# A change to a kernel

A Trainium2 kernel in raw Bass. Each change is traced through the code before it is run; then its result is given, and at the end why.

## The inputs

From the reference program:

~~~python
D_MODEL = 1024
BATCH = 1
SEQ = 512
DEPTH = 1
CHUNK = 64
D_MIX = D_MODEL
D_MLSTM = D_MIX // 2
N_MLSTM_HEADS = 4
DH_MLSTM = D_MLSTM // N_MLSTM_HEADS
CONV_W = 4
D_GMLP = D_MIX - D_MLSTM
N_GMLP_GROUPS = 8
DG_GMLP = D_GMLP // N_GMLP_GROUPS
GMLP_BLOCK = 128
D_IN = 4 * D_MLSTM + 2 * N_MLSTM_HEADS + 2 * D_GMLP
N_EXPERT_GROUPS = 4
EXPERTS_PER_GROUP = 8
N_EXPERTS = N_EXPERT_GROUPS * EXPERTS_PER_GROUP
TOP_K = 2
D_FF_EXPERT = 512
MOE_BLOCK = 128
EPS = 1e-6
DEPTH_2 = 2
N_MIXERS = 2
N_HGRN_LAYERS = (DEPTH_2 + 1) // 2
N_ATTN_LAYERS = DEPTH_2 // 2
HGRN_EXPAND = 128
HGRN_HEADS = D_MODEL // HGRN_EXPAND
HGRN_KEY_DIM = HGRN_EXPAND
HGRN_VAL_DIM = D_MODEL // HGRN_HEADS
HGRN_QK_WIDTH = HGRN_HEADS * HGRN_KEY_DIM
HGRN_V_WIDTH = HGRN_HEADS * HGRN_VAL_DIM
HGRN_IN_WIDTH = 2 * HGRN_QK_WIDTH + 2 * HGRN_V_WIDTH
HGRN_CHUNK = 64
ATTN_HEAD_DIM = 128
DILATED_GROUPS = ((128, 1), (512, 4), (2048, 16))
HEADS_PER_GROUP = 4
N_GROUPS = len(DILATED_GROUPS)
def setup_inputs(seed=0):
    out = dict(first_inputs(seed))
    for name, value in second_inputs(seed + 1).items():
        if name != "x":
            out[name + "_2"] = value
    return out
def setup_inputs(seed=0):
    import zlib
    import numpy as np
    out = dict(_drawn_inputs(seed))
    spreads = {}
    factors = {'b_igate': 64.0,
     'g_gmlp_v': 128.384,
     'b_spatial': 200.0,
     'b_router_group': 3.001,
     'b_router_expert': 3.042,
     'norm_mix_2': 3.174,
     'norm_ffn_2': 3.084,
     'hgrn_lb_logits_2': 2.816,
     'hgrn_out_norm_2': 4.092,
     'final_norm_2': 7.119}
    for name, (base, spread) in spreads.items():
        noise = np.random.default_rng([zlib.crc32(name.encode()), seed]).standard_normal(out[name].shape)
        drawn = base * np.exp(spread * noise) if base else spread * noise
        out[name] = __import__('jax').numpy.asarray(drawn.astype(out[name].dtype))
    for name, factor in factors.items():
        out[name] = (out[name] * factor).astype(out[name].dtype)
    return out
~~~

## The kernel

This version passes the check below. Parts that the changes do not touch are left out, as marked.

~~~python
from contextlib import ExitStack
import numpy as np
import concourse.bass as bass
from concourse import mybir
ALU = mybir.AluOpType
ACT = mybir.ActivationFunctionType
AX = mybir.AxisListType
F32 = mybir.dt.float32
F32R = mybir.dt.float32r
I32 = mybir.dt.int32
U32 = mybir.dt.uint32
P = 128
T = 512
TB = T // P
D = 1024
# ... lines 16 to 24 left out
HH = 8
# ... lines 26 to 56 left out
C_COLS, C_N = columns(("ident", P), ("upper", P), ("strict", P), ("ones", P), ("blocks64", P), ("negmask", P),
# ... lines 58 to 61 left out
P3_COLS, P3_N = columns(("n_mix", 2 * KC), ("n_ffn", 2 * KC), ("lb", 3 * KC), ("og", 1), ("fin", D),
# ... lines 63 to 65 left out
        self.sem, self.n, self.per_trip, self.trip, self.start = sem, 0, 0, None, 0
# ... lines 67 to 80 left out
def build(nc, x_in, weights_in, constants_in, phase1_in, phase2_in, phase3_in, out):
    with ExitStack() as ctx:
        def sem(name):
            return ctx.enter_context(nc.semaphore(name))
# ... lines 85 to 92 left out
        at_b = at_a + 24 * T * 4
# ... lines 94 to 96 left out
        def place(name, shape, at, dt=F32):
            return nc.alloc_sbuf_tensor_at(name, [P] + shape, dt, offset=at)
        KB2 = T * 4
# ... lines 100 to 105 left out
        def cols(tile, table, name):
            at, n = table[name]
            return tile[:, at:at + n]
        ident, ones = cols(con, C_COLS, "ident"), cols(con, C_COLS, "ones")
        eps = cols(con, C_COLS, "eps")
# ... lines 111 to 165 left out
        both, row, lift = tiny("both", [TB, NE]), tiny("row", [TB, NE]), tiny("lift", [TB, NE])
# ... lines 167 to 187 left out
        par3 = place("par3", [P3_N], at_par)
        sq = [place(f"sq{n}", [T], at_a2 + n * KB2) for n in range(2)]
        rms = place("rms", [T], at_a2 + 2 * KB2)
        u_tmp = place("u_tmp", [T], at_a2 + 3 * KB2)
        o_hi = place("o_hi", [HH, T], at_b, F32R)
        o_lo = place("o_lo", [HH, T], at_b + 8 * KB2, F32R)
        fx = place("fx", [2, T], at_b + 16 * KB2)
# ... lines 195 to 201 stand in the diff
        q_dec = [place(f"q_dec{n}", [T], at_a2 + (5 + 2 * n) * KB2) for n in range(2)]
        b_exp = place("b_exp", [2], at_x + 352)
        turn = place("turn", [8], at_x + 576)
        lbs = [place(f"lbs{n}", [KC], at_x + 384 + 32 * n) for n in range(6)]
# ... lines 206 to 217 left out
        at_stat = at_par + P3_COLS["levels"][0] * 4
# ... lines 219 to 231 left out
            width = (256, P, P)[g]
            at = h * 1024 if g == 0 else 4096 + (g - 1) * 2048 + h * 512
            return prob[:, at:at + TB * width].rearrange("p (b s) -> p b s", b=TB)
        def group_order(ap, g):
# ... lines 236 to 243 stand in the diff
        def query_part(pool, p, hh, n):
            w = 64 >> n
            pool.wait_ge(lev_exp, p * 14 + (7 * hh + n + 1))
            if n >= 2:
                pool.wait_ge(lev_ready, p * 16 + (8 * hh + n - 1))
            def view(ap):
                return ap.rearrange("p (n t) -> p n t", t=2 * w)[:, :, w:]
            nc.gpsimd.tensor_tensor(view(q_dec[n % 2][:]), view(fx[:, n % 2]), view(qry[:, hh]), ALU.mult).then_inc(q_ready, 1)
        bank = [ctx.enter_context(nc.psum_tensor(f"bank{n}", [P, T], F32)) for n in range(8)]
# ... lines 253 to 289 left out
        proj_ready, f_sig, f_ready, f_log, run_ready = (sem("proj_ready"), sem("f_sig"), sem("f_ready"), sem("f_log"),
                                                        sem("run_ready"))
        q_taken, v_taken, g_taken = sem("q_taken"), sem("v_taken"), sem("g_taken")
        set_up, gap_to_ref, lev_exp, k_ready, q_ready = (sem("set_up"), sem("gap_to_ref"), sem("lev_exp"),
# ... lines 294 to 301 stand in the diff
        order_stored, order_landed, share_arg, share_exp, share_ready = [
            sem(n) for n in ("order_stored", "order_landed", "share_arg", "share_exp", "share_ready")]
        p_ready, p_turned, pt_ready, ao_sum, ao_hi_ready, ao_lo_ready = [
            sem(n) for n in ("p_ready", "p_turned", "pt_ready", "ao_sum", "ao_hi_ready", "ao_lo_ready")]
# ... lines 306 to 309 left out
        def _(sp):
# ... lines 311 to 315 left out
            with sp.Fori(1, STREAM_END // RAW) as i:
                for j in range(RAW):
                    sp.wait_ge(lo_ready, i * RAW + (j + 1 - RAW))
                    sp.dma_start(raw[:, j], weights_in[bass.ds(i * RAW + j, 1)].rearrange("u p n -> p (u n)")) \
# ... lines 320 to 326 left out
        def _(pe):
# ... lines 328 to 395 left out
            for h in range(H1):
# ... lines 397 to 428 left out
                nc.tensor.matmul(bank[6][:], ones, ml_b[:], start=True, stop=True).then_inc(h_ss, 1)
# ... lines 430 to 551 left out
            def norm(k):
                at = norm_bank(k)
                for c in range(KC):
                    pe.wait_ge(n_sq, KC * k + c + 1)
                    nc.tensor.matmul(at[:], ones, sq[c % 2][:], start=c == 0, stop=c == KC - 1).then_inc(n_sum, 1)
# ... lines 557 to 571 left out
            norm(0)
            normed(0)
            pe.wait_ge(set_up, 5)
            with pe.Fori(0, HH // 2) as p:
# ... lines 576 to 581 stand in the diff
                        pe.wait_ge(q_taken, p * 2 + 2)
                    for half in range(2):
                        out_bank = bank[(2 * j + half) % 4]
                        if j == 2:
                            for b in range(2):
                                tokens = slice((2 * half + b) * P, (2 * half + b) * P + P)
                                mm = token_chunk(out_bank[:, b * 256:b * 256 + 256], j % 2, tokens)
# ... lines 589 to 594 stand in the diff
                            pe.wait_ge(k_ready, p * 14 + (7 * hh + n + 1))
                            pe.wait_ge(q_ready, p * 14 + (7 * hh + n + 1))
                        if n >= 2:
                            pe.wait_ge(lev_taken, p * 16 + (8 * hh + n - 1))
                        for b in range(TB):
                            t = slice(b * P, b * P + P)
# ... lines 601 to 623 stand in the diff
            def ffn(l, u0):
                norm(1 + 2 * l)
                normed(1 + 2 * l)
                def unit(n, done, i=None):
# ... lines 628 to 734 left out
        def _(act):
            steps = Count(act_step)
            def chain(instruction):
                act.wait_ge(act_step, steps.mark(instruction))
            def split(n):
# ... lines 740 to 742 left out
                nc.scalar.activation(w_hi[:, n % 2], raw[:, n % RAW], ACT.Copy).then_inc(hi_ready, 1)
            act.wait_ge(x_landed, 16)
            for b in range(TB):
                if b:
                    act.wait_ge(sq_ready, b)
                nc.scalar.activation(junk[:], res[:, b], ACT.Square, accum_out=small[:, 0, b:b + 1]).then_inc(sq_ready, 1)
            act.wait_ge(rms_arg, 1)
            nc.scalar.activation(small[:, 2], small[:, 1], ACT.Sqrt).then_inc(root_ready, 1)
# ... lines 751 to 754 left out
            for c in range(KC):
                act.wait_ge(turned, c + 1)
                nc.scalar.activation(u_hi[:, c], bank[c % 4][:], ACT.Copy,
                                     scale=cols(par1, P1_COLS, "n1g")[:, c:c + 1]).then_inc(u_hi_ready, 1)
            for n in range(N_IN):
                split(n + 1)
                for half in range(2):
                    q = 2 * n + half
                    ready = (in_ready, n + 1) if half == 0 else (unit_used, n + 1)
                    if q < 8:
                        act.wait_ge(in_conv, q + 1)
                        nc.scalar.activation(qk[:, q], qk[:, q], ACT.Silu).then_inc(qk_ready, 1)
# ... lines 767 to 779 left out
                if n == 1:
                    act.wait_ge(soft_arg, 1)
                    chain(nc.scalar.activation(r_e[0:H1, :], r_e[0:H1, :], ACT.Exp))
                    nc.scalar.activation(r_e[0:H1, :], r_e[0:H1, :], ACT.Ln, bias=1.0).then_inc(soft_log, 1)
                if n == 3:
                    act.wait_ge(rows_ready, 1)
                    nc.scalar.activation(e_neg_m[0:H1, :], e_neg_m[0:H1, :], ACT.Exp, scale=-1.0).then_inc(em_ready, 1)
# ... lines 787 to 793 left out
                if n == 7:
                    act.wait_ge(rms_arg, 2)
                    nc.scalar.activation(small[:, 6], small[:, 5], ACT.Sqrt).then_inc(root_ready, 1)
            for h in range(H1):
# ... lines 798 to 802 left out
                nc.scalar.activation(gm_b[:], gm_a[:], ACT.Square).then_inc(gated_sq, 1)
# ... lines 804 to 806 left out
                nc.scalar.activation(gm_b[:], bank[7][:], ACT.Sqrt, scale=1.0 / 64, bias=eps).then_inc(gated_root, 1)
                act.wait_ge(h_ready, h + 1)
                nc.scalar.activation(ml_b[:], ml_a[:], ACT.Square).then_inc(h_sq, 1)
                act.wait_ge(yg_ready, h + 1)
                nc.scalar.activation(u_hi[:, 4 + h], gm_a[:], ACT.Copy).then_inc(yg_hi, 1)
                act.wait_ge(h_ss, h + 1)
                nc.scalar.activation(ml_b[:], bank[6][:], ACT.Sqrt, scale=1.0 / P, bias=eps).then_inc(h_root, 1)
                act.wait_ge(ym_ready, h + 1)
                nc.scalar.activation(u_hi[:, h], ml_a[:], ACT.Copy).then_inc(ym_hi, 1)
# ... lines 816 to 818 left out
            for b in range(TB):
# ... lines 820 to 822 left out
                nc.scalar.activation(y_rows[:, 0], res[:, b], ACT.Square, accum_out=rms2[:, 0, b:b + 1]).then_inc(sq_ready, 1)
            act.wait_ge(rms_arg, 3)
            nc.scalar.activation(rms2[:, 2], rms2[:, 1], ACT.Sqrt).then_inc(root_ready, 1)
# ... lines 826 to 828 left out
            for c in range(KC):
                act.wait_ge(turned, KC + c + 1)
                nc.scalar.activation(u_hi[:, c], bank[c % 4][:], ACT.Copy).then_inc(u_hi_ready, 1)
            act.wait_ge(router_arg, 1)
            nc.scalar.activation(gap[:], gap[:], ACT.Exp).then_inc(router_exp, 1)
            act.wait_ge(router_arg, 2)
            nc.scalar.activation(best[:, 5], best[:, 4], ACT.Exp).then_inc(router_exp, 1)
            def expert_tokens():
                nc.scalar.activation(xe_hi[:, 0:4], bank[0][:].rearrange("p (c t) -> p c t", c=4), ACT.Copy)
                nc.scalar.activation(xe_hi[:, 4:8], bank[1][:].rearrange("p (c t) -> p c t", c=4), ACT.Copy) \
                    .then_inc(xe_hi_ready, 1)
            def split_of(i, c):
                act.wait_ge(raw_landed[c % RAW], i * (16 * 2 * PER_EXPERT // RAW) + 16 * ((U_MOE + c) // RAW + 1))
                act.wait_ge(unit_used, i * (2 * PER_EXPERT) + (U_MOE + c - 3))
                nc.scalar.activation(hi_slot(c), raw[:, c % RAW], ACT.Copy).then_inc(hi_ready, 1)
            def expert_pair(i, last):
                for b in range(2):
# ... lines 846 to 848 left out
                    end = last and b == 1
                    split_of(i, c0 + 4)
                    act.wait_ge(unit_used, u0 + 2)
                    nc.scalar.activation(gate[:], bank[2][:], ACT.Silu).then_inc(silu_ready, 1)
                    split_of(i, c0 + 5)
                    if not end:
# ... lines 855 to 857 left out
                    nc.scalar.activation(hid_hi[:], bank[4][:].rearrange("p (c t) -> p c t", c=4), ACT.Copy)                         .then_inc(hid_hi_ready, 1)
                    act.wait_ge(xe_turned, e + 2)
                    expert_tokens()
                    if not end:
# ... lines 862 to 864 left out
                    nc.scalar.activation(y_rows[:, b, 0:512], bank[5][:], ACT.Copy)
                    nc.scalar.activation(y_rows[:, b, 512:1024], bank[6][:], ACT.Copy).then_inc(y_ready, 1)
                    if not end:
# ... lines 868 to 878 left out
            with act.If(overflowing(act)):
                with act.Fori(0, N_OVER) as v:
                    act.wait_ge(over_products, v * 4 + 1)
                    nc.scalar.activation(over_xe[:, 0:4], bank[0][:].rearrange("p (c t) -> p c t", c=4), ACT.Copy)
                    nc.scalar.activation(over_xe[:, 4:8], bank[1][:].rearrange("p (c t) -> p c t", c=4), ACT.Copy) \
                        .then_inc(over_copies, 1)
                    act.wait_ge(over_products, v * 4 + 2)
                    nc.scalar.activation(gate[:], bank[2][:], ACT.Silu).then_inc(over_copies, 1)
                    act.wait_ge(over_products, v * 4 + 3)
                    nc.scalar.activation(over_hidt[:], bank[4][:].rearrange("p (c t) -> p c t", c=4), ACT.Copy) \
                        .then_inc(over_copies, 1)
                    act.wait_ge(over_products, v * 4 + 4)
                    nc.scalar.activation(y_rows[:, 0, 0:512], bank[5][:], ACT.Copy)
                    nc.scalar.activation(y_rows[:, 0, 512:1024], bank[6][:], ACT.Copy).then_inc(over_copies, 1)
            for b in range(TB):
# ... lines 894 to 896 left out
                nc.scalar.activation(x_rows[:, 0], res[:, b], ACT.Square, accum_out=rms2[:, 4, b:b + 1]).then_inc(sq_ready, 1)
            act.wait_ge(rms_arg, 4)
            nc.scalar.activation(rms2[:, 6], rms2[:, 5], ACT.Sqrt).then_inc(root_ready, 1)
            def norm(k, wait_chunk):
                for c in range(KC):
# ... lines 902 to 904 left out
                    nc.scalar.activation(sq[c % 2][:], hs[:, c], ACT.Square).then_inc(n_sq, 1)
                act.wait_ge(n_sum, KC * k + KC)
                nc.scalar.activation(rms[:], norm_bank(k)[:], ACT.Sqrt, scale=1.0 / D, bias=eps).then_inc(n_root, 1)
                for c in range(KC):
                    act.wait_ge(u_ready, KC * k + c + 1)
                    nc.scalar.activation(u_hi[:, c], u_tmp[:], ACT.Copy).then_inc(u_hi_ready, 1)
            def split_trip(n, i, per):
                act.wait_ge(raw_landed[n % RAW], i * (16 * per // RAW) + 16 * (n // RAW + 1))
                act.wait_ge(unit_used, i * per + (n - 1))
                nc.scalar.activation(w_hi[:, n % 2], raw[:, n % RAW], ACT.Copy).then_inc(hi_ready, 1)
# ... lines 915 to 920 stand in the diff
                act.wait_ge(proj_ready, p * 4 + 1)
                nc.scalar.activation(fx[:, 0], bank[0][:], ACT.Sigmoid).then_inc(f_sig, 1)
                act.wait_ge(unit_used, p * 4 + (U_HG + 1))
                nc.scalar.activation(fx[:, 1], bank[1][:], ACT.Sigmoid).then_inc(f_sig, 1)
                split_trip(U_HG + 2, p, 4)
                for hh in range(2):
                    act.wait_ge(f_ready, p * 2 + (hh + 1))
                    nc.scalar.activation(fx[:, hh], fx[:, hh], ACT.Ln).then_inc(f_log, 1)
# ... lines 929 to 965 stand in the diff
                base = l * FC
                norm(1 + 2 * l, lambda c: act.wait_ge(h_added, 24 * l + c + 1))
                def unit(n, chunk, slot, i=None):
# ... lines 969 to 976 left out
                    nc.scalar.activation(f_gate[s][:], bank[2 * s][:], ACT.Silu).then_inc(f_silu, 1)
                    act.wait_ge(f_prod, at(chunk + 1))
                    dst = hid2_hi[:, slot] if i is None else hid2_hi[:, bass.ds(i * 4 + slot, 1)].rearrange("p c t -> p (c t)")
                    nc.scalar.activation(dst, f_hid[s][:], ACT.Copy).then_inc(f_hi, 1)
# ... lines 981 to 996 left out
            for g in range(3):
                for half in range(2):
# ... lines 999 to 1001 left out
                    for b in range(2):
                        nc.scalar.activation(vals[:, g, 2 * b:2 * b + 2, half * 256:half * 256 + 256],
                                             bank[b][:].rearrange("p (b c) -> p b c", b=2), ACT.Copy).then_inc(v_ready, 1)
                for pair in range(2):
                    for kind in range(2):
                        split(U_QKV + 6 * g + 2 + 2 * pair + kind + 1)
                    for half in range(2):
# ... lines 1009 to 1011 left out
                        nc.scalar.activation(pr, pr, ACT.Exp, scale=DH_SCALE).then_inc(sc_exp, 1)
            act.wait_ge(share_arg, 1)
            for g in range(3):
                last = nc.scalar.activation(share[:, g], share[:, g], ACT.Exp, scale=DH_SCALE)
            last.then_inc(share_exp, 1)
            for m in range(3 * AH):
# ... lines 1018 to 1021 left out
                last = nc.scalar.activation(flat[:, 0:T], bank[at][:], ACT.Copy)
                if g == 0:
                    last = nc.scalar.activation(flat[:, T:T + 384], bank[at + 1][:, 0:384], ACT.Copy)
                last.then_inc(pt_ready, 1)
                act.wait_ge(ao_sum, m + 1)
                nc.scalar.activation(natural_order(ao_hi[:, m], g), group_order(bank[at + 2][:], g), ACT.Copy) \
# ... lines 1028 to 1031 left out
            for b in range(TB):
                act.wait_ge(fin_turned, b + 1)
                for half in range(2):
                    if b or half:
                        act.wait_ge(sq_ready, 4 * TB + 2 * b + half)
                    nc.scalar.activation(out_sq[:], bank[2 * b + half][:], ACT.Square,
                                         accum_out=out_rms[:, half, b:b + 1]).then_inc(sq_ready, 1)
            act.wait_ge(rms_arg, 5)
            nc.scalar.activation(out_rms[:, 4], out_rms[:, 3], ACT.Sqrt).then_inc(root_ready, 1)
        @block.vector
        def _(dve):
            steps = Count(dve_step)
            def chain(instruction):
                dve.wait_ge(dve_step, steps.mark(instruction))
            def split(n):
                dve.wait_ge(hi_ready, n + 1)
                nc.vector.tensor_tensor(w_lo[:, n % 2], raw[:, n % RAW], w_hi[:, n % 2].bitcast(F32), ALU.subtract) \
# ... lines 1049 to 1056 left out
            nc.vector.tensor_tensor(wif_lo[:], cols(par1, P1_COLS, "w_if").rearrange("p (k c) -> p k c", k=KC),
                                    wif_hi[:].bitcast(F32), ALU.subtract).then_inc(narrow_lo, 1)
            split(0)
            for c in range(KC):
                dve.wait_ge(u_hi_ready, c + 1)
                nc.vector.scalar_tensor_tensor(u_lo[:, c], bank[c % 4][:], cols(par1, P1_COLS, "n1g")[:, c:c + 1],
                                               u_hi[:, c].bitcast(F32), ALU.mult, ALU.subtract).then_inc(u_lo_ready, 1)
# ... lines 1064 to 1083 left out
            for n in range(N_IN):
                split(n + 1)
                for half in range(2):
# ... lines 1087 to 1093 left out
                    for back in (1, 2, 3):
                        last = nc.vector.scalar_tensor_tensor(qk[:, q, back:], src[:, 0:T - back], tap[3 - back],
# ... lines 1096 to 1115 left out
            for h in range(H1):
# ... lines 1117 to 1128 left out
                bias = cols(par1, P1_COLS, "b_sp")[:, h * P:(h + 1) * P].unsqueeze(1).to_broadcast([P, TB, P])
# ... lines 1130 to 1135 left out
                for j in range(TB):
                    at = (bank[1][:], bank[2][:, 0:384], bank[3][:, 0:256], bank[3][:, 256:384])[j]
                    last = nc.vector.scalar_tensor_tensor(dec[:, j, j * P:], at, DH_SCALE, dec[:, j, j * P:],
# ... lines 1139 to 1179 left out
            nc.vector.tensor_tensor(wr_lo[:], cols(par2, P2_COLS, "w_r").rearrange("p (k c) -> p k c", k=KC),
                                    wr_hi[:].bitcast(F32), ALU.subtract).then_inc(narrow_lo, 1)
# ... lines 1182 to 1199 left out
            nc.vector.tensor_tensor(gap[:], logit[:, :, 0:EG], over_last(best[:, 0], EG), ALU.subtract).then_inc(router_arg, 1)
# ... lines 1201 to 1208 left out
            nc.vector.tensor_tensor(best[:, 4], best[:, 3], best[:, 2], ALU.subtract).then_inc(router_arg, 1)
# ... lines 1210 to 1251 left out
            def expert_tokens():
                nc.vector.tensor_tensor(xe_lo[:, 0:4], bank[0][:].rearrange("p (c t) -> p c t", c=4),
                                        xe_hi[:, 0:4].bitcast(F32), ALU.subtract)
                nc.vector.tensor_tensor(xe_lo[:, 4:8], bank[1][:].rearrange("p (c t) -> p c t", c=4),
                                        xe_hi[:, 4:8].bitcast(F32), ALU.subtract).then_inc(xe_lo_ready, 1)
            def split_of(i, c):
                dve.wait_ge(hi_ready, i * (2 * PER_EXPERT) + (U_MOE + c + 1))
                nc.vector.tensor_tensor(lo_slot(c), raw[:, c % RAW], hi_slot(c).bitcast(F32), ALU.subtract).then_inc(lo_ready, 1)
            def expert_pair(i, last):
                for b in range(2):
# ... lines 1262 to 1264 left out
                    end = last and b == 1
# ... lines 1266 to 1270 left out
                    if not end:
                        split_of(i, c0 + 6)
                    dve.wait_ge(hid_hi_ready, e + 1)
                    nc.vector.tensor_tensor(hid_lo[:], bank[4][:].rearrange("p (c t) -> p c t", c=4),
                                            hid_hi[:].bitcast(F32), ALU.subtract).then_inc(hid_lo_ready, 1)
                    if not end:
# ... lines 1277 to 1279 left out
                    if not end:
# ... lines 1281 to 1296 left out
            for k in range(2):
                for b in range(TB):
                    last = nc.vector.scalar_tensor_tensor(res[:, b], y_pairs[:, b, k], weight[:, k, b:b + 1], res[:, b],
# ... lines 1300 to 1308 left out
            chain(nc.vector.reciprocal(rms2[:, 7], rms2[:, 6]))
# ... lines 1310 to 1316 left out
            def norm(k, gains):
                dve.wait_ge(n_root, k + 1)
                chain(nc.vector.reciprocal(rms[:], rms[:]))
                for c in range(KC):
# ... lines 1321 to 1325 left out
                    nc.vector.tensor_tensor(u_lo[:, c], u_tmp[:], u_hi[:, c].bitcast(F32), ALU.subtract) \
                        .then_inc(u_lo_ready, 1)
            def split_trip(n, i, per):
                dve.wait_ge(hi_ready, i * per + (n + 1))
                nc.vector.tensor_tensor(w_lo[:, n % 2], raw[:, n % RAW], w_hi[:, n % 2].bitcast(F32), ALU.subtract) \
# ... lines 1331 to 1342 left out
            g_mix, g_ffn = cols(par3, P3_COLS, "n_mix"), cols(par3, P3_COLS, "n_ffn")
# ... lines 1344 to 1346 left out
            nc.vector.tensor_tensor(lb_view, lb_view, lbs[0][:].unsqueeze(1).to_broadcast([P, 3, KC]), ALU.subtract) \
# ... lines 1348 to 1352 left out
            chain(nc.vector.reciprocal(lbs[2][:], lbs[1][:]))
            low, span = lbs[3], lbs[4]
            chain(nc.vector.tensor_tensor(low[:], lb_view[:, 0], lbs[2][:], ALU.mult))
# ... lines 1356 to 1361 stand in the diff
                for hh in range(2):
                    h = bass.ds(p * 2 + hh, 1)
                    dve.wait_ge(f_sig, p * 2 + (hh + 1))
                    chain(nc.vector.tensor_scalar(fx[:, hh], fx[:, hh], span[:, h], low[:, h], ALU.mult, ALU.add))
                    nc.vector.tensor_scalar(key[:, hh], fx[:, hh], -1.0, 1.0, ALU.mult, ALU.add).then_inc(f_ready, 1)
                split_trip(U_HG + 2, p, 4)
# ... lines 1368 to 1374 stand in the diff
                        if n < 7:
                            w = 64 >> n
                            dve.wait_ge(lev_exp, p * 14 + (7 * hh + n + 1))
# ... lines 1378 to 1412 stand in the diff
                base = l * FC
                norm(1 + 2 * l, g_ffn[:, l * KC:l * KC + KC])
                def unit(n, chunk, slot, i=None):
# ... lines 1416 to 1425 left out
                    c = slice(slot, slot + 1) if i is None else bass.ds(i * 4 + slot, 1)
                    nc.vector.tensor_tensor(hid2_lo[:, c].rearrange("p c t -> p (c t)"), f_hid[s][:],
                                            hid2_hi[:, c].bitcast(F32).rearrange("p c t -> p (c t)"), ALU.subtract) \
# ... lines 1429 to 1442 left out
            cos, sin = cols(par3, P3_COLS, "cos"), cols(par3, P3_COLS, "sin")
            band = cols(par3, P3_COLS, "band")
# ... lines 1445 to 1490 left out
            for g in range(3):
                last = nc.vector.tensor_tensor(share[:, g], nat[g][:, :, 0:AH], top[:], ALU.subtract)
# ... lines 1493 to 1498 left out
            chain(nc.vector.reciprocal(den[:], den[:]))
            for g in range(3):
                nc.vector.tensor_tensor(share[:, g], share[:, g], den[:], ALU.mult).then_inc(share_ready, 1)
            for m in range(3 * AH):
# ... lines 1503 to 1505 left out
                nc.vector.tensor_tensor(natural_order(ao_lo[:, m], g), group_order(bank[at + 2][:], g),
                                        natural_order(ao_hi[:, m].bitcast(F32), g), ALU.subtract).then_inc(ao_lo_ready, 1)
# ... lines 1508 to 1513 left out
            chain(nc.vector.reciprocal(out_rms[:, 5], out_rms[:, 4]))
            for b in range(TB):
                if b >= 2:
                    dve.wait_ge(out_stored[b % 2], 16)
                for half in range(2):
                    c = slice(half * T, half * T + T)
                    last = nc.vector.scalar_tensor_tensor(out_tile[b % 2][:, c], bank[2 * b + half][:], out_rms[:, 5, b:b + 1],
                                                          cols(par3, P3_COLS, "fin")[:, c], ALU.mult, ALU.mult)
                last.then_inc(fin_ready, 1)
        @block.gpsimd
        def _(pool):
# ... lines 1525 to 1536 left out
            for b in range(TB):
                for k in range(2):
                    nc.gpsimd.indirect_dma_start(
                        out=slot_table, out_offset=bass.IndirectOffsetOnAxis(ap=dest[:, k, b:b + 1], axis=0),
# ... lines 1541 to 1548 left out
            def gather(e):
                nc.gpsimd.indirect_dma_start(
                    out=x_rows[:, e % 2], out_offset=None, in_=token_rows,
                    in_offset=bass.IndirectOffsetOnAxis(ap=slots[:, e, 0:1], axis=0),
# ... lines 1553 to 1555 left out
            for e in range(NE):
                pool.wait_ge(y_ready, e + 1)
                nc.gpsimd.indirect_dma_start(
                    out=pair_rows, out_offset=bass.IndirectOffsetOnAxis(ap=slots[:, e, 1:2], axis=0),
# ... lines 1560 to 1566 left out
            with pool.If(overflowing(pool)):
                for v in range(N_OVER):
                    at_unit = pool.value_load(over_int[0:1, v:v + 1]) * PER_EXPERT + U_MOE
                    pool.dma_start(over_weights[:], weights_in[bass.ds(at_unit, 4)].rearrange("u p n -> p u n"))                         .then_inc(over_w, 16)
                    nc.gpsimd.indirect_dma_start(
                        out=x_rows[:, 0], out_offset=None, in_=token_rows,
                        in_offset=bass.IndirectOffsetOnAxis(ap=over_slots[:, v, 0:1], axis=0),
                        bounds_check=T - 1, oob_is_err=False).then_inc(over_x, 16)
                    pool.wait_ge(over_products, v * 4 + 2)
                    pool.dma_start(over_weights[:, 0:2], weights_in[bass.ds(at_unit + 4, 2)].rearrange("u p n -> p u n"))                         .then_inc(over_w, 16)
                    pool.wait_ge(over_copies, v * 4 + 4)
                    nc.gpsimd.indirect_dma_start(
                        out=pair_rows, out_offset=bass.IndirectOffsetOnAxis(ap=over_slots[:, v, 1:2], axis=0),
# ... lines 1580 to 1584 left out
            pool.dma_start(par3[:], phase3_in).then_inc(params_landed, 16)
            pool.wait_ge(u_lo_ready, 3 * KC)
            for tile in (k_dec[0], k_dec[1], q_dec[0], q_dec[1], ws):
                nc.gpsimd.memset(tile[:], 0.0).then_inc(set_up, 1)
            with pool.Fori(0, HH // 2) as p:
                for hh in range(2):
                    if hh == 0:
# ... lines 1592 to 1598 stand in the diff
                        x3 = fx[:, n % 2].rearrange("p (n t) -> p n t", t=2 * w)
                        ref = r3[:, :, w - 1:w].to_broadcast([P, T // (2 * w), w])
                        if n >= 2:
                            pool.wait_ge(k_ready, p * 14 + (7 * hh + n - 1))
                            pool.wait_ge(q_ready, p * 14 + (7 * hh + n - 1))
                        nc.gpsimd.tensor_tensor(x3[:, :, 0:w], ref, r3[:, :, 0:w], ALU.subtract)
                        nc.gpsimd.tensor_tensor(x3[:, :, w:], r3[:, :, w:], ref, ALU.subtract).then_inc(gap_to_ref, 1)
# ... lines 1606 to 1615 left out
            def sub_max(m):
# ... lines 1617 to 1619 left out
                nc.gpsimd.tensor_tensor(pr, pr, stat[g][:, :, h:h + 1].to_broadcast(list(pr.shape)), ALU.subtract) \
# ... lines 1621 to 1722 left out
def phase3(a):
# ... lines 1724 to 1731 left out
    key, query = t, s
# ... lines 1733 to 1756 left out
~~~

## The check

Each version is built for the chip and then run in the instruction-level simulator with its race detector on. The run must end, and the outputs must be finite and agree with the reference within bounds. A version can fail by a data race, a semaphore race, a deadlock, NaN or inf, wrong values, a read of memory that it has not written, or a refusal by the build. The simulator fills memory that was never written with NaN and refuses most reads of bytes that still belong to an earlier tile.

## Change 1, to the kernel above

~~~diff
--- before.py
+++ after.py
@@ -195,7 +195,10 @@
         key = place("key", [2, T], at_b + 18 * KB2)
         run = place("run", [2, T], at_b + 20 * KB2)
         qry = place("qry", [2, T], at_b + 22 * KB2)
-        sg = place("sg", [2, T], at_b + 24 * KB2)
+        far_q = place("far_q", [T], at_b + 24 * KB2)
+        far_k = place("far_k", [T], at_b + 25 * KB2)
+        o_raw = place("o_raw", [HH, T], at_b)
+        o_tmp = place("o_tmp", [HH, T], at_b + 8 * KB2)
         val = place("val", [TB, 256], at_b + 26 * KB2)
         ws = place("ws", [TB, T], at_a2)
         k_dec = [place(f"k_dec{n}", [T], at_a2 + (4 + 2 * n) * KB2) for n in range(2)]
@@ -236,8 +239,10 @@
             return ap.rearrange("q (r p) -> q p r", r=STEP[g])
         def natural_order(ap, g):
             return ap.rearrange("q (p r) -> q p r", r=STEP[g])
+        def head_of(tile, p, hh):
+            return tile[:, bass.ds(p * 2 + hh, 1)].rearrange("p h t -> p (h t)")
         lb_tile = cols(par3, P3_COLS, "lb")
-        HG_STEPS = 2 + 2 * 4
+        HG_STEPS = 2 + 2 * 2 + 2
         PROJ_ATTN = 4 * (HH // 2) + FC
         def norm_bank(k):
             return bank[0 if k else 7]
@@ -294,8 +299,8 @@
                                                          sem("k_ready"), sem("q_ready"))
         lev_ready, lev_taken = sem("lev_ready"), sem("lev_taken")
         far_exp, far_kq, far_ready, far_taken = sem("far_exp"), sem("far_kq"), sem("far_ready"), sem("far_taken")
-        o_sum, o_sq, o_ss, o_root, o_ready, o_hi_ready, o_lo_ready = [
-            sem(n) for n in ("o_sum", "o_sq", "o_ss", "o_root", "o_ready", "o_hi_ready", "o_lo_ready")]
+        o_sum, o_sq, o_gated, o_ss, o_root, o_ready, o_hi_ready, o_lo_ready = [
+            sem(n) for n in ("o_sum", "o_sq", "o_gated", "o_ss", "o_root", "o_ready", "o_hi_ready", "o_lo_ready")]
         f_silu, f_prod, f_hi, f_lo = sem("f_silu"), sem("f_prod"), sem("f_hi"), sem("f_lo")
         v_ready, rope_mul, rope_ready, sc_ready, sc_max, sc_gap, sc_exp, sc_sum = [
             sem(n) for n in ("v_ready", "rope_mul", "rope_ready", "sc_ready", "sc_max", "sc_gap", "sc_exp", "sc_sum")]
@@ -576,6 +581,8 @@
                 for j in range(4):
                     pe.wait_ge(hi_ready, p * 4 + (U_HG + j + 1))
                     pe.wait_ge(lo_ready, p * 4 + (U_HG + j + 1))
+                    if j == 1:
+                        pe.wait_ge(f_sig, p * 2 + 1)
                     if j == 2:
                         pe.wait_ge(f_ready, p * 2 + 2)
                     if j == 3:
@@ -589,6 +596,18 @@
                         else:
                             mm = feature_chunk(out_bank[:], j % 2, half)
                         mm.then_inc(proj_ready if half == 0 else unit_used, 1)
+                    if j >= 2:
+                        pe.wait_ge(far_kq, p * 2 + (j - 1))
+                        if j == 3:
+                            pe.wait_ge(far_taken, p * 2 + 1)
+                        nc.tensor.matmul(bank[6][:, 0:128], far_k[:, 0:128], far_q[:, 0:128], start=True, stop=True)
+                        nc.tensor.matmul(bank[6][:, 128:384], far_k[:, 384:512], far_q[:, 128:384], start=True, stop=True)
+                        nc.tensor.matmul(bank[7][:, 0:256], far_k[:, 128:256], far_q[:, 128:384], start=True, stop=True)
+                        nc.tensor.matmul(bank[7][:, 256:384], far_k[:, 256:384], far_q[:, 384:512], start=True, stop=True)                             .then_inc(far_ready, 1)
+                def head_square(hh):
+                    pe.wait_ge(o_sq, p * 2 + (hh + 1))
+                    pe.wait_ge(o_gated, p * 2 + (hh + 1))
+                    nc.tensor.matmul(bank[2 + hh][:], ones, (far_q, far_k)[hh][:], start=True, stop=True).then_inc(o_ss, 1)
                 for hh in range(2):
                     for n in range(8):
                         if n < 7:
@@ -601,23 +620,17 @@
                             left, right = (k_dec[n % 2][:, t], q_dec[n % 2][:, t]) if n < 7 else (key[:, hh, t], qry[:, hh, t])
                             mm = nc.tensor.matmul(bank[4 + n % 2][:, t], left, right, start=True, stop=True)
                         mm.then_inc(lev_ready, 1)
-                    pe.wait_ge(far_kq, p * 2 + (hh + 1))
-                    k_far, q_far = k_dec[0], q_dec[0]
-                    nc.tensor.matmul(bank[6][:, 0:128], k_far[:, 0:128], q_far[:, 0:128], start=True, stop=True)
-                    nc.tensor.matmul(bank[6][:, 128:384], k_far[:, 384:512], q_far[:, 128:384], start=True, stop=True)
-                    nc.tensor.matmul(bank[7][:, 0:256], k_far[:, 128:256], q_far[:, 128:384], start=True, stop=True)
-                    nc.tensor.matmul(bank[7][:, 256:384], k_far[:, 256:384], q_far[:, 384:512], start=True, stop=True) \
-                        .then_inc(far_ready, 1)
+                        if hh == 1 and n == 1:
+                            head_square(0)
                     pe.wait_ge(lev_taken, p * 16 + (8 * hh + 8))
                     pe.wait_ge(far_taken, p * 2 + (hh + 1))
                     if hh == 0:
                         pe.wait_ge(v_taken, p * 2 + 2)
                     for b in range(TB):
-                        mm = nc.tensor.matmul(bank[6][:, b * P:], val[:, b, hh * P:hh * P + P], ws[:, b, 0:T - b * P],
+                        mm = nc.tensor.matmul(bank[hh][:, b * P:], val[:, b, hh * P:hh * P + P], ws[:, b, 0:T - b * P],
                                               start=b == 0, stop=b == TB - 1)
                     mm.then_inc(o_sum, 1)
-                    pe.wait_ge(o_sq, p * 2 + (hh + 1))
-                    nc.tensor.matmul(bank[7][:], ones, fx[:, 0], start=True, stop=True).then_inc(o_ss, 1)
+                head_square(1)
             pe.wait_ge(o_hi_ready, HH)
             pe.wait_ge(o_lo_ready, HH)
             out_rows(U_HGO, HH, o_hi, o_lo)
@@ -915,6 +928,22 @@
             norm(0, lambda c: act.wait_ge(h0_ready, c + 1))
             act.wait_ge(lb_arg, 1)
             nc.scalar.activation(lb_tile, lb_tile, ACT.Exp).then_inc(lb_exp, 1)
+            def far_exponentials(p, hh):
+                act.wait_ge(run_ready, p * 2 + (hh + 1))
+                nc.scalar.activation(far_q[:, 0:256], run[:, hh, 128:384], ACT.Exp)
+                nc.scalar.activation(far_q[:, 384:512], run[:, hh, 384:512], ACT.Exp)
+                for b in range(3):
+                    end = run[:, hh, b * P + P - 1:b * P + P]
+                    nc.scalar.activation(far_k[:, b * P:b * P + P], run[:, hh, b * P:b * P + P], ACT.Exp, bias=end, scale=-1.0)
+                nc.scalar.activation(b_exp[:], run[:, hh, 255:384:128], ACT.Exp).then_inc(far_exp, 1)
+            def far_scores(p, hh):
+                act.wait_ge(far_ready, p * 2 + (hh + 1))
+                nc.scalar.activation(ws[:, 0, 128:512], bank[6][:, 0:384], ACT.Copy)
+                nc.scalar.activation(ws[:, 1, 128:384], bank[7][:, 0:256], ACT.Copy)
+                nc.scalar.activation(ws[:, 2, 128:256], bank[7][:, 256:384], ACT.Copy).then_inc(far_taken, 1)
+            def head_squares(p, hh):
+                act.wait_ge(o_sum, p * 2 + (hh + 1))
+                nc.scalar.activation((far_q, far_k)[hh][:], bank[hh][:], ACT.Square).then_inc(o_sq, 1)
             with act.Fori(0, HH // 2) as p:
                 split_trip(U_HG + 1, p, 4)
                 act.wait_ge(lo_ready, p * 4 + (U_HG + 2))
@@ -929,37 +958,32 @@
                 act.wait_ge(unit_used, p * 4 + (U_HG + 2))
                 for hh in range(2):
                     nc.scalar.activation(qry[:, hh], bank[2 + hh][:], ACT.Silu).then_inc(q_taken, 1)
+                far_exponentials(p, 0)
                 split_trip(U_HG + 3, p, 4)
                 act.wait_ge(unit_used, p * 4 + (U_HG + 3))
                 for hh in range(2):
-                    nc.scalar.activation(val[:, 2 * hh:2 * hh + 2], bank[hh][:].rearrange("p (b c) -> p b c", b=2), ACT.Copy) \
-                        .then_inc(v_taken, 1)
+                    nc.scalar.activation(val[:, 2 * hh:2 * hh + 2], bank[hh][:].rearrange("p (b c) -> p b c", b=2), ACT.Copy)                         .then_inc(v_taken, 1)
+                far_scores(p, 0)
+                far_exponentials(p, 1)
                 split_trip(U_HG + 4, p, 4)
                 act.wait_ge(unit_used, p * 4 + (U_HG + 4))
                 for hh in range(2):
-                    nc.scalar.activation(sg[:, hh], bank[2 + hh][:], ACT.Silu).then_inc(g_taken, 1)
+                    nc.scalar.activation(head_of(o_raw, p, hh), bank[2 + hh][:], ACT.Silu).then_inc(g_taken, 1)
                 for hh in range(2):
                     for n in range(7):
                         act.wait_ge(gap_to_ref, p * 14 + (7 * hh + n + 1))
                         nc.scalar.activation(fx[:, n % 2], fx[:, n % 2], ACT.Exp).then_inc(lev_exp, 1)
-                    act.wait_ge(k_ready, p * 14 + (7 * hh + 7))
-                    act.wait_ge(q_ready, p * 14 + (7 * hh + 7))
-                    nc.scalar.activation(fx[:, 0, 0:384], run[:, hh, 128:512], ACT.Exp)
-                    for b in range(3):
-                        end = run[:, hh, b * P + P - 1:b * P + P]
-                        nc.scalar.activation(fx[:, 1, b * P:b * P + P], run[:, hh, b * P:b * P + P], ACT.Exp, bias=end, scale=-1.0)
-                    nc.scalar.activation(b_exp[:], run[:, hh, 255:384:128], ACT.Exp).then_inc(far_exp, 1)
-                    act.wait_ge(far_ready, p * 2 + (hh + 1))
-                    nc.scalar.activation(ws[:, 0, 128:512], bank[6][:, 0:384], ACT.Copy)
-                    nc.scalar.activation(ws[:, 1, 128:384], bank[7][:, 0:256], ACT.Copy)
-                    nc.scalar.activation(ws[:, 2, 128:256], bank[7][:, 256:384], ACT.Copy).then_inc(far_taken, 1)
-                    act.wait_ge(o_sum, p * 2 + (hh + 1))
-                    nc.scalar.activation(fx[:, 0], bank[6][:], ACT.Square).then_inc(o_sq, 1)
+                        if hh == 1 and n == 1:
+                            head_squares(p, 0)
+                            far_scores(p, 1)
+                head_squares(p, 1)
+                for hh in range(2):
+                    norm_of = (far_q, far_k)[hh]
                     act.wait_ge(o_ss, p * 2 + (hh + 1))
-                    nc.scalar.activation(fx[:, 1], bank[7][:], ACT.Sqrt, scale=1.0 / P, bias=eps).then_inc(o_root, 1)
+                    nc.scalar.activation(norm_of[:], bank[2 + hh][:], ACT.Sqrt, scale=1.0 / P, bias=eps).then_inc(o_root, 1)
+                for hh in range(2):
                     act.wait_ge(o_ready, p * 2 + (hh + 1))
-                    nc.scalar.activation(o_hi[:, bass.ds(p * 2 + hh, 1)].rearrange("p h t -> p (h t)"), fx[:, 0], ACT.Copy) \
-                        .then_inc(o_hi_ready, 1)
+                    nc.scalar.activation(head_of(o_hi, p, hh), head_of(o_tmp, p, hh), ACT.Copy).then_inc(o_hi_ready, 1)
             for n in range(U_HGO, U_HGO + 4):
                 split(n + 1)
             def ffn(l, u0):
@@ -1356,6 +1380,19 @@
             chain(nc.vector.tensor_scalar(span[:], low[:], -1.0, 1.0, ALU.mult, ALU.add))
             reset = cols(par3, P3_COLS, "reset")
             levels = cols(par3, P3_COLS, "levels").bitcast(U32).rearrange("p (n t) -> p n t", n=8)
+            def far_sides(p, hh):
+                dve.wait_ge(q_taken, p * 2 + (hh + 1))
+                dve.wait_ge(far_exp, p * 2 + (hh + 1))
+                nc.vector.tensor_tensor(far_q[:, 0:256], far_q[:, 0:256], qry[:, hh, 128:384], ALU.mult)
+                chain(nc.vector.tensor_tensor(far_q[:, 384:512], far_q[:, 384:512], qry[:, hh, 384:512], ALU.mult))
+                chain(nc.vector.tensor_tensor(far_k[:, 0:384], far_k[:, 0:384], key[:, hh, 0:384], ALU.mult))
+                nc.vector.tensor_scalar(far_k[:, 384:512], far_k[:, 0:128], b_exp[:, 0:1], None, ALU.mult)
+                nc.vector.tensor_scalar(far_q[:, 256:384], far_q[:, 384:512], b_exp[:, 1:2], None, ALU.mult)                     .then_inc(far_kq, 1)
+            def gate_outputs(p, hh):
+                dve.wait_ge(g_taken, p * 2 + (hh + 1))
+                dve.wait_ge(o_sq, p * 2 + (hh + 1))
+                raw_out = head_of(o_raw, p, hh)
+                nc.vector.scalar_tensor_tensor(raw_out, bank[hh][:], cols(par3, P3_COLS, "og"), raw_out, ALU.mult, ALU.mult)                     .then_inc(o_gated, 1)
             with dve.Fori(0, HH // 2) as p:
                 steps.enter(p, HG_STEPS)
                 split_trip(U_HG + 1, p, 4)
@@ -1368,7 +1405,9 @@
                 for hh in range(2):
                     dve.wait_ge(f_log, p * 2 + (hh + 1))
                     nc.vector.tensor_tensor_scan(run[:, hh], reset, fx[:, hh], 0.0, ALU.mult, ALU.add).then_inc(run_ready, 1)
+                far_sides(p, 0)
                 split_trip(U_HG + 3, p, 4)
+                far_sides(p, 1)
                 split_trip(U_HG + 4, p, 4)
                 for hh in range(2):
                     for n in range(9):
@@ -1378,35 +1417,26 @@
                             if n >= 2:
                                 dve.wait_ge(lev_ready, p * 16 + (8 * hh + n - 1))
                             view = lambda ap: ap.rearrange("p (n t) -> p n t", t=2 * w)[:, :, 0:w]
-                            nc.vector.tensor_tensor(view(k_dec[n % 2][:]), view(fx[:, n % 2]), view(key[:, hh]), ALU.mult) \
-                                .then_inc(k_ready, 1)
+                            nc.vector.tensor_tensor(view(k_dec[n % 2][:]), view(fx[:, n % 2]), view(key[:, hh]), ALU.mult)                                 .then_inc(k_ready, 1)
+                        if hh == 1 and n == 1:
+                            gate_outputs(p, 0)
                         if n >= 1:
                             dve.wait_ge(lev_ready, p * 16 + (8 * hh + n))
                             if n >= 2:
                                 dve.wait_ge(lev_taken, p * 16 + (8 * hh + n - 1))
                             nc.vector.memset(turn[:, n - 1:n], 0.0)
                             nc.vector.copy_predicated(ws[:, :, 0:P], levels[:, n - 1].unsqueeze(1).to_broadcast([P, TB, P]),
-                                                      bank[4 + (n - 1) % 2][:].rearrange("p (b t) -> p b t", b=TB)) \
-                                .then_inc(lev_taken, 1)
-                    k_far, q_far = k_dec[0], q_dec[0]
-                    dve.wait_ge(far_exp, p * 2 + (hh + 1))
-                    chain(nc.vector.tensor_tensor(k_far[:, 0:384], fx[:, 1, 0:384], key[:, hh, 0:384], ALU.mult))
-                    nc.vector.tensor_tensor(q_far[:, 0:256], fx[:, 0, 0:256], qry[:, hh, 128:384], ALU.mult)
-                    chain(nc.vector.tensor_tensor(q_far[:, 384:512], fx[:, 0, 256:384], qry[:, hh, 384:512], ALU.mult))
-                    nc.vector.tensor_scalar(k_far[:, 384:512], k_far[:, 0:128], b_exp[:, 0:1], None, ALU.mult)
-                    nc.vector.tensor_scalar(q_far[:, 256:384], q_far[:, 384:512], b_exp[:, 1:2], None, ALU.mult) \
-                        .then_inc(far_kq, 1)
+                                                      bank[4 + (n - 1) % 2][:].rearrange("p (b t) -> p b t", b=TB))                                 .then_inc(lev_taken, 1)
+                gate_outputs(p, 1)
+                for hh in range(2):
+                    norm_of = (far_q, far_k)[hh]
                     dve.wait_ge(o_root, p * 2 + (hh + 1))
-                    chain(nc.vector.reciprocal(fx[:, 1], fx[:, 1]))
-                    chain(nc.vector.scalar_tensor_tensor(fx[:, 0], bank[6][:], cols(par3, P3_COLS, "og"), fx[:, 1],
-                                                         ALU.mult, ALU.mult))
-                    dve.wait_ge(g_taken, p * 2 + 2)
-                    nc.vector.tensor_tensor(fx[:, 0], fx[:, 0], sg[:, hh], ALU.mult).then_inc(o_ready, 1)
+                    chain(nc.vector.reciprocal(norm_of[:], norm_of[:]))
+                    nc.vector.tensor_tensor(head_of(o_tmp, p, hh), head_of(o_raw, p, hh), norm_of[:], ALU.mult)                         .then_inc(o_ready, 1)
+                for hh in range(2):
                     dve.wait_ge(o_hi_ready, p * 2 + (hh + 1))
-                    h = bass.ds(p * 2 + hh, 1)
-                    nc.vector.tensor_tensor(o_lo[:, h].rearrange("p h t -> p (h t)"), fx[:, 0],
-                                            o_hi[:, h].bitcast(F32).rearrange("p h t -> p (h t)"), ALU.subtract) \
-                        .then_inc(o_lo_ready, 1)
+                    nc.vector.tensor_tensor(head_of(o_lo, p, hh), head_of(o_tmp, p, hh), head_of(o_hi, p, hh).bitcast(F32),
+                                            ALU.subtract).then_inc(o_lo_ready, 1)
             steps.leave(HH // 2)
             add_rows(U_HGO, 2, None)
             def ffn(l, u0):
@@ -1592,7 +1622,9 @@
                         pool.wait_ge(run_ready, p * 2 + 2)
                         pool.wait_ge(q_taken, p * 2 + 2)
                     else:
-                        pool.wait_ge(o_lo_ready, p * 2 + 1)
+                        pool.wait_ge(k_ready, p * 14 + 7)
+                        pool.wait_ge(q_ready, p * 14 + 7)
+                        pool.wait_ge(lev_ready, p * 16 + 7)
                     for n in range(7):
                         w = 64 >> n
                         r3 = run[:, hh].rearrange("p (n t) -> p n t", t=2 * w)
~~~

### Trace

1. The hunks in order.
 - Tiles: `sg` (24 to 26 KB2 above `at_b`) becomes `far_q` (24) and `far_k` (25). `o_raw` is laid on `o_hi`'s bytes (0 to 8) and `o_tmp` on `o_lo`'s (8 to 16).
 - Helpers: `head_of`; `HG_STEPS` becomes 2+2*2+2.
 - Semaphores: `o_gated` is added.
 - PE: an `f_sig` wait at j=1; far matmuls into banks 6 and 7 after j=2 and j=3; `head_square` into banks 2 and 3; AV into `bank[hh]`.
 - Act: `far_exponentials`, `far_scores`, `head_squares`; gate into `o_raw`; sqrt and `o_hi` at the trip's end; the `k_ready`/`q_ready` waits dropped.
 - DVE: `far_sides`, `gate_outputs`, a new tail.
 - Pool: the `o_lo_ready` wait for hh=1 becomes `k_ready`, `q_ready`, `lev_ready` waits.

2. Space: `far_q`+`far_k` fill exactly the 2 KB2 of `sg`; `val` still starts at 26. `o_raw` ends at 8, `o_tmp` at 16, where `fx` starts. No growth.

3. Is `HG_STEPS` right? Chains per trip: 2 in the `span`/`low` loop, 2 per `far_sides` (4), 2 reciprocals: 8. The constant is 2+4+2=8, so the looped `dve_step` targets match.

4. Does the projection stage deadlock? Trip 0, counts relative to the trip.
 - PE j=0 fills banks 0 and 1. Act raises `f_sig` 1 after `proj_ready` 1, so the j=1 wait `p * 2 + 1` is met without j=1.
 - j=1 gives `q_taken` 1 and 2. DVE scans after `f_log`, giving `run_ready` 1 and 2. Act's `far_exponentials(p, 0)` raises `far_exp` 1; DVE's `far_sides(p, 0)` raises `far_kq` 1.
 - PE j=2 needs the unit U_HG+2, split by both engines before these calls. Its `unit_used` increment precedes the wait `far_kq >= p*2+1`, so Act can take `val`. PE then raises `far_ready` 1.
 - Act's `far_scores(p, 0)` raises `far_taken` 1, then `far_exponentials(p, 1)` runs. DVE has passed `split_trip(U_HG + 3)`, since Act issued its half before `v_taken`; `far_sides(p, 1)` gives `far_kq` 2.
 - PE j=3 raises `unit_used`, then meets `far_kq` 2 and `far_taken` 1.
 No cycle. Trip 3 has the same relations with offset 6.

5. Does the level stage deadlock? For hh=1 Act issues level exponents 0 and 1, then waits `o_sum >= p*2+1`.
 - PE raised it before its hh=1 loop, having needed `lev_taken` 8, `far_taken` 1 and `v_taken` 2; none depends on Act's hh=1 work.
 - DVE does n=0, then n=1's `k_dec`, then `gate_outputs(p, 0)`, which waits `o_sq` 1, just raised.
 - PE's `head_square(0)` follows level 1, whose `k_ready` p*14+9 precedes the gate in DVE order and whose `q_ready` 9 comes from Pool after `lev_exp` 9.
 - Pool's n=2 needs only `k_ready` and `q_ready` p*14+8. Act's `far_scores(p, 1)` needs `far_ready` 2, past.
 The stage runs through.

6. Can `far_q`/`far_k` be overwritten early?
 - Head 1's exponentials follow `far_scores(p, 0)`, which waited `far_ready` 1, after PE read and after DVE's writes (`far_kq` 1). `b_exp` is covered alike.
 - `head_squares(p, 0)` writes `far_q` before Act itself waits `far_ready` 2. PE issued head 1's far matmuls before AV 0, and the Trainium skill says matmuls start and complete in program order, so `o_sum` 1 means those reads ended.
 - Sqrt rewrites after `o_ss`; the next trip's Exp follows `o_ready` 2, after DVE's multiply. Closed.

7. Who writes every column read? `far_q`: 0:256 and 384:512 by Exp, 256:384 by the last `tensor_scalar`. `far_k`: three blocks by Exp, 384:512 from 0:128. Both dependent reads follow a chain. The unchained first product shares the in-order DVE queue ending in `far_kq`. `key` was written by DVE without a chain, but `far_exp` follows `run_ready`, `f_log` and `f_ready`, so it has landed. The columns match the removed arithmetic: old `fx[:, 0, 256:384]` held `run` 384:512.

8. PSUM banks.
 - AV 0 and 1 write banks 0 and 1 after `v_taken` 2. Act squares the bank, then DVE's gate waits `o_sq`, so the two readers do not meet.
 - Bank 2 is rewritten by `head_square(0)` after `o_gated` 1, which followed `g_taken` 1; bank 3 after `o_gated` 2 and `g_taken` 2.
 - Next trip, j=0 overwrites banks 0 and 1: `head_square(1)` already waited `o_sq` 2 and `o_gated` 2. j=1 overwrites banks 2 and 3: Act's sqrts precede that trip's sigmoid, and `f_sig >= p*2+1` comes after them. The Trainium skill calls ScalarE's queue strict FIFO.
 - Banks 6 and 7: head 1 waits `far_taken` 1; the next trip's head 0 follows AV 1, which waited `far_taken` 2.

9. `ws`. Head 0's far scores in trip p+1 follow `far_ready` issued after the previous AV 1. Head 1's follow `o_sum` 1. DVE's `copy_predicated` for hh=1 waits `lev_ready` 9, issued after AV 0. Columns 0:128 and 128 upward are disjoint. Pool's memset precedes through PE's `set_up` 5.

10. Do the dropped waits leave `fx`, `k_dec` or `q_dec` exposed?
 - Pool at hh=1 overwrites `fx` after `k_ready` 7 and `q_ready` 7, the last two readers.
 - `q_dec[0]` was last read by level 6, and `lev_ready` 7 covers that. DVE waited `lev_ready` 8 before `k_dec`.
 - The next trip's sigmoid writes `fx` after `proj_ready`, which PE issues after level 6 waited `k_ready` 14 and `q_ready` 14.
 - Without the far products in `k_dec[0]` and `q_dec[0]`, the off-half columns hold zeros or older level data, finite and removed by the `levels` mask.

11. The aliased outputs. Gate Silu writes `o_raw` h; DVE gates in place; its later read follows `o_root`, `o_ss`, `o_gated`. Act writes `o_hi` h over `o_raw` h after `o_ready`, so the reader is done. `o_lo` over `o_tmp` is elementwise at identical addresses, after `o_hi_ready`, which means Act's read ended. Trip 1 uses heads 2 and 3, leaving finished heads alone.

12. Values and legality. (o·gain·silu(g))·(1/rms) equals the old order apart from rounding; squares come from ungated o. `gate_outputs` has one PSUM tensor. The matmuls use F32 SBUF operands. `o_tmp`, `o_lo` and `o_hi` give one instruction three register-held offsets; the removed form had two, and the Trainium skill does not say a limit. One extra semaphore against the 256 on the core, of which some are reserved; the total is not printed.

13. No fault was found. The riskiest access is `head_squares(p, 0)` writing `far_q` ahead of the wait on `far_ready`; `act.wait_ge(o_sum, p * 2 + (hh + 1))` closes it through PE order. Next is bank 3 across trips, closed by `pe.wait_ge(f_sig, p * 2 + 1)`. The forecast is a pass; the remaining doubt lies in the builder's handling of the new operands.

Verdict before the run: it passes the check (chance of passing: 87 in 100).

### Result

The version passed the check.

## Why change 1 passed

A near version failed with a data race:

~~~text
PsumBankConflict: PSUM bank conflict (core 0): DVE READ(bank0) and the earlier Activation READ(bank0) both use PSUM bank 0, partitions 0-31, and nothing orders them: the earlier instruction is Activation instruction #571 and engine DVE is only synchronized with Activation instructions through #570.
Prior Instruction I-7794 : ACT Activation wait:S[o_sum]>=R[Activation_tmp_7696] out=[dt.float32@far_q_140_set:[[512, 128], [1, 512]]] in=[dt.float32@bank0_set:[[512, 128], [1, 512]], 0, 1, 0] func=ActivationFunctionType.Square  update:S[o_sq]++1
[cut]
~~~

From that version to this one:

~~~diff
--- before.py
+++ after.py
@@ -1391,5 +1391,5 @@
             def gate_outputs(p, hh):
                 dve.wait_ge(g_taken, p * 2 + (hh + 1))
-                dve.wait_ge(o_sum, p * 2 + (hh + 1))
+                dve.wait_ge(o_sq, p * 2 + (hh + 1))
                 raw_out = head_of(o_raw, p, hh)
                 nc.vector.scalar_tensor_tensor(raw_out, bank[hh][:], cols(par3, P3_COLS, "og"), raw_out, ALU.mult, ALU.mult)                     .then_inc(o_gated, 1)
~~~

The near version breaks at the attention-sum bank. `head_squares` reads `bank[hh]` on Activation with `ACT.Square`, and `gate_outputs` reads the same bank on DVE. Both depend on PE's `o_sum`, so that semaphore alone would release the two readers together.

The near version differs only in waiting `o_sum` in `gate_outputs`. Its message names this pair: DVE READ(bank0) against Activation READ(bank0), the prior instruction being I-7794, a Square that writes `far_q` and updates `o_sq`. DVE was "only synchronized with Activation instructions through #570", one short of #571.

Here `dve.wait_ge(o_sq, p * 2 + (hh + 1))` waits for the increment carried by that Square itself, so DVE reads the bank only after Activation has finished. For `hh` 0 the target is `p * 2 + 1`, for `hh` 1 it is `p * 2 + 2`.

The rule is in the message and in the Trainium skill's PSUM page: two engines on one bank and quadrant must be ordered, reads against reads included. Before the change, `dve.wait_ge(o_root, p * 2 + (hh + 1))` ordered DVE's read of `bank[6]` behind Square, through `o_sq`, PE's matmul and `o_ss`.

The near version was not run on a chip; by that page its collision could return wrong data.

The trace in hindsight. The forecast was right. Step 8 decided it: it names both readers of banks 0 and 1 and closes them with "DVE's gate waits `o_sq`". Step 13 ranked `far_q` and bank 3 above that pair, though the near version broke at the pair. No step's conclusion is false, but two sentences are loose. Step 4's offset of 6 in trip 3 holds for the semaphores raised twice a trip, while `proj_ready` and `unit_used` are offset by 12. Step 5's "needs only" holds for Pool's `fx` subtractions at n=2, while `query_part` for that level also waits `lev_exp` p*14+10 and `lev_ready` p*16+9. Recounted: `HG_STEPS` is 2+4+2=8 and the trip's chains are 2+4+2=8; on PE head 1's level 1 waits `k_ready` p*14+9, and DVE's first `copy_predicated` of head 1 waits `lev_ready` p*16+9. The result settles, for this build and the simulator, the doubt of step 12 over three register-held offsets and the extra semaphore, and the deadlock questions of steps 4 and 5. Step 10 rests partly on the call of `query_part`, which is left out.

To carry over. When work is moved so that two engines read one PSUM bank after the same matmul, check that the second reader waits on the first reader's own increment, or on a later one from which that reader's completion follows, rather than only on the matmul's, since two reads of a bank also conflict.
